# A change to a kernel

A Trainium2 kernel in raw Bass. Each change is traced through the code before it is run; then its result is given, and at the end why.

## The inputs

From the reference program:

~~~python
D_MODEL = 1024
BATCH = 1
SEQ = 1024
DEPTH = 1
CHUNK = 64
Q_BLOCK = 128
CONV_WIDTH = 512
CONV_GROUPS = 8
CONV_K = 3
MLA_HEADS = 4
QK_NOPE = 128
QK_ROPE = 64
QK_HEAD = QK_NOPE + QK_ROPE
V_HEAD = 128
Q_LORA = 384
KV_LORA = 256
MLA_WIDTH = MLA_HEADS * V_HEAD
ROPE_THETA = 10000.0
MIX_WIDTH = CONV_WIDTH + MLA_WIDTH
IN_PROJ = 3 * CONV_WIDTH + Q_LORA + KV_LORA + QK_ROPE
N_EXPERTS = 32
TOP_K = 4
D_FF = 1024
SWIGLU_LIMIT = 7.0
SWIGLU_ALPHA = 1.702
EPS = 1e-6
kernel_name = "hymba_conv_mla_moe_streaming_block"
_drawn_inputs = setup_inputs
def setup_inputs(seed: int = 0) -> dict:
    key = jax.random.key(seed)
    ks = jax.random.split(key, 18)
    def nrm(k, shape, scale):
        return jax.random.normal(k, shape, jnp.float32) * scale
    def gain(k, shape):
        return 1.0 + 0.02 * jax.random.normal(k, shape, jnp.float32)
    L = DEPTH
    return {
        "x": nrm(ks[0], (BATCH, SEQ, D_MODEL), 1.0),
        "norm_mix": gain(ks[1], (L, D_MODEL)),
        "w_in": nrm(ks[2], (L, D_MODEL, IN_PROJ), D_MODEL ** -0.5),
        "conv_w": nrm(ks[3], (L, CONV_K, CONV_WIDTH), CONV_K ** -0.5),
        "q_norm": gain(ks[4], (L, Q_LORA)),
        "w_uq": nrm(ks[5], (L, Q_LORA, MLA_HEADS * QK_HEAD), Q_LORA ** -0.5),
        "kv_norm": gain(ks[6], (L, KV_LORA)),
        "w_ukv": nrm(ks[7], (L, KV_LORA, MLA_HEADS * (QK_NOPE + V_HEAD)), KV_LORA ** -0.5),
        "q_head_norm": gain(ks[8], (L, QK_HEAD)),
        "k_head_norm": gain(ks[9], (L, QK_HEAD)),
        "w_o": nrm(ks[10], (L, MIX_WIDTH, D_MODEL), MIX_WIDTH ** -0.5),
        "norm_ffn": gain(ks[11], (L, D_MODEL)),
        "w_router": nrm(ks[12], (L, D_MODEL, N_EXPERTS), D_MODEL ** -0.5),
        "b_router": nrm(ks[13], (L, N_EXPERTS), 0.01),
        "w_gate_up": nrm(ks[14], (L, N_EXPERTS, D_MODEL, 2 * D_FF), D_MODEL ** -0.5),
        "b_gate_up": nrm(ks[15], (L, N_EXPERTS, 2 * D_FF), 0.02),
        "w_down": nrm(ks[16], (L, N_EXPERTS, D_FF, D_MODEL), D_FF ** -0.5),
        "b_down": nrm(ks[17], (L, N_EXPERTS, D_MODEL), 0.02),
    }
def setup_inputs(seed=0):
    import zlib
    import numpy as np
    out = dict(_drawn_inputs(seed))
    spreads = {}
    factors = {'q_norm': 5.887,
     'kv_norm': 4.949,
     'q_head_norm': 7.746,
     'k_head_norm': 8.0,
     'b_gate_up': 16.595,
     'b_down': 19.199,
     'norm_ffn': 4.252,
     'b_router': 5.422}
    for name, (base, spread) in spreads.items():
        noise = np.random.default_rng([zlib.crc32(name.encode()), seed]).standard_normal(out[name].shape)
        drawn = base * np.exp(spread * noise) if base else spread * noise
        out[name] = __import__('jax').numpy.asarray(drawn.astype(out[name].dtype))
    for name, factor in factors.items():
        out[name] = (out[name] * factor).astype(out[name].dtype)
    return out
~~~

## The kernel

This version passes the check below. Parts that the changes do not touch are left out, as marked.

~~~python
from contextlib import ExitStack, contextmanager
import numpy as np
import concourse.bass as bass
from concourse import mybir
ALU = mybir.AluOpType
ACT = mybir.ActivationFunctionType
AX_X = mybir.AxisListType.X
F32 = mybir.dt.float32
BF16 = mybir.dt.bfloat16
I32 = mybir.dt.int32
U32 = mybir.dt.uint32
P = 128
SEQ, D = 1024, 1024
NT = SEQ // P
KD = D // P
CONV, TAPS = 512, 3
NF = CONV // P
HEADS, NOPE, ROPE, VH = 4, 128, 64, 128
HALF = ROPE // 2
QKH = NOPE + ROPE
QL, KVL = 384, 256
LOW = QL + KVL + ROPE
IN_PROJ = 3 * CONV + LOW
QW, KVW = HEADS * QKH, HEADS * (NOPE + VH)
NCQ, NCKV = QL // P, KVL // P
E, TOPK, FF = 32, 4, 1024
LIMIT, ALPHA = 7.0, 1.702
EPS = 1e-6
THETA = 10000.0
CHUNK = 64
SCALE = 1.0 / QKH ** 0.5
NEG = -3.0e38
SLOTS = 160
G = SLOTS // 32
Q = P // 32
QD = D // Q
MAX_TILES = E + (SEQ * TOPK - E) // SLOTS
LEVELS = -(-SEQ // SLOTS)
GROUP = 6
GROUPS = -(-(MAX_TILES + 1) // GROUP)
TABLE = 68
WIDTHS = [P, P + 8, P + 20, SLOTS]
PIECES = 6
EARLY = 3
H_ROWS = 4
PIECE = 2048
NC = FF // P
HALVES = 2
NH = NC // HALVES
PART = 4
ROOM = LEVELS * SLOTS
LISTED = E * ROOM
def constants():
    tok = np.arange(SEQ, dtype=np.float32).reshape(NT, P)
    inv = (np.float32(THETA) ** (-np.arange(HALF, dtype=np.float32) / np.float32(HALF))).astype(np.float32)
    ang = (tok[:, :, None] * inv[None, None, :]).astype(np.float32)
    cos = np.cos(ang).astype(np.float32).transpose(1, 0, 2).reshape(P, NT * HALF)
    sin = np.sin(ang).astype(np.float32).transpose(1, 0, 2).reshape(P, NT * HALF)
    p = np.arange(P, dtype=np.float32)[:, None]
    lane = p % 32 + 32 * np.arange(G, dtype=np.float32)[None, :]
    parts = {
        "ident": np.eye(P, dtype=np.float32),
        "before": (p < np.arange(P, dtype=np.float32)[None, :]).astype(np.float32),
        "ones": np.ones((P, P), np.float32),
        "cos": cos, "sin": sin, "nsin": -sin,
        "expert": np.tile(np.arange(E, dtype=np.float32), (P, 1)),
        "padq": Q * (SEQ + lane) + p // 32,
        "quarter": p // 32,
        "tokp": p,
        "tokens": Q * (p + P * np.arange(NT, dtype=np.float32)[None, :]),
        "room": np.tile(np.arange(E, dtype=np.float32) * ROOM, (P, 1)),
        "eps": np.full((P, 1), EPS, np.float32),
    }
    at, where = 0, {}
    for name, a in parts.items():
        where[name] = (at, a.shape[1])
        at += a.shape[1]
    return np.ascontiguousarray(np.concatenate(list(parts.values()), 1).astype(np.float32)), where
def empty_lists():
    entry = np.zeros((LISTED, 2), np.uint32)
    entry[:, 0] = Q * (SEQ + np.arange(LISTED) % SLOTS)
    return entry
def schedule():
    steps = [("NX", 0), ("HNa", 0), ("HNb", 0)]
    units = NT * HEADS
    def unit(n):
        part = [("TPa", n)]
        if n + 1 < units and (n + 1) % HEADS:
            part.append(("S", n + 1))
        if n // HEADS >= 4:
            part.append(("TPb", n))
        part.append(("PV", n))
        if n + 1 < units and (n + 1) % HEADS:
            part.append(("EX", n + 1))
        return part
    for i in range(NT):
        new, old = HEADS * (i - 1), HEADS * (i - 2)
# ... lines 98 to 100 left out
        if i > 1:
            steps += unit(old + 2) + [("SC", old + 3)]
        steps.append(("C", i))
        if i > 1:
            steps.append(("TPa", old + 3))
        if i:
            steps.append(("QR", i - 1))
        if i > 1:
            steps += unit(old + 3)[1:]
        steps.append(("X", i))
        if i:
            steps += [("S", new), ("EX", new)]
        steps.append(("CT", i))
        if i:
            steps.append(("SC", new))
        steps.append(("BC", i))
        if i:
            steps += unit(new)
        if i + 1 < NT:
            steps.append(("HNa", i + 1))
        if i:
            steps.append(("SC", new + 1))
        steps.append(("UQ", i))
        if i + 1 < NT:
            steps.append(("HNb", i + 1))
        steps.append(("UKV", i))
        if i:
            steps += unit(new + 1) + [("SC", new + 2)]
    e = NT - 1
    b, z = HEADS * (e - 1), HEADS * e
    steps += unit(b + 2) + [("SC", b + 3), ("QQ", e), ("QK", e), ("TPa", b + 3), ("QR", e)] + unit(b + 3)[1:]
    steps += [("S", z), ("EX", z), ("SC", z), ("WO", 0)]
    steps += unit(z) + [("SC", z + 1), ("BT", 0), ("WO", 1), ("HA", 0)]
    steps += unit(z + 1) + [("SC", z + 2), ("WO", 2), ("HB", 0)]
    steps += unit(z + 2) + [("SC", z + 3), ("WO", 3)] + unit(z + 3)
    steps += [("WO", 4), ("RT", 0), ("HA", 1), ("HB", 1), ("WO", 5), ("RT", 1), ("HA", 2)]
    for i in range(3, e):
        steps += [("WO", 2 * i), ("HB", i - 1), ("WO", 2 * i + 1), ("RT", i - 1), ("HA", i)]
    return steps + [("HB", e - 1), ("RT", e - 1), ("WO", 2 * e), ("RK", e - 1), ("WO", 2 * e + 1),
                    ("HA", e), ("HB", e), ("RT", e), ("RK", e)]
@contextmanager
def expert_tiles(eng, used):
    with eng.Fori(0, GROUPS * GROUP, GROUP) as first:
        with eng.If(first < used):
            with eng.Fori(first, first + GROUP) as t:
                yield t
class Chain:
    def __init__(self, eng, sem, wait=None):
        self.wait, self.sem, self.base, self.n = wait or eng.wait_ge, sem, 0, 0
    def at(self, base):
        self.base, self.n = base, 0
    def link(self, ins):
        self.n += 1
        ins.then_inc(self.sem, 1)
        self.wait(self.sem, self.base + self.n)
def mid(ap, n):
    return ap.rearrange("p (o n) -> p o n", o=1).to_broadcast([ap.shape[0], n, ap.shape[1]])
def last(ap, n):
    return ap.rearrange("p (n o) -> p n o", o=1).to_broadcast([ap.shape[0], ap.shape[1], n])
def build(nc, I, out):
    consts_np, where = constants()
    NCONST = consts_np.shape[1]
    consts_dram = nc.inline_tensor(consts_np, name="shape_constants").ap()
    empty_dram = nc.inline_tensor(empty_lists(), name="empty_lists").ap()
    ctx = ExitStack()
    with ctx:
        def sb(name, shape, dt=F32):
            return ctx.enter_context(nc.sbuf_tensor(name, shape, dt))
        def sem(name):
            return ctx.enter_context(nc.semaphore(name))
        consts = sb("consts", [P, NCONST])
        K = {n: consts[:, a:a + w] for n, (a, w) in where.items()}
# ... lines 173 to 176 left out
        g_mix = sb("g_mix", [P, KD])
        g_q = sb("g_q", [P, NCQ + NCKV])
        taps = sb("taps", [P, TAPS, NF])
        gq_row = sb("gq_row", [P, QKH])
        gk_row = sb("gk_row", [P, QKH])
        stat = sb("stat", [P, 40])
        attn_stat = sb("attn_stat", [P, 144])
        gsum = sb("gsum", [P, 2])
        psum = ctx.enter_context(nc.psum_tensor("psum", [P, 8 * 512], F32))
        bank = [psum[:, b * 512:(b + 1) * 512] for b in range(8)]
        AREA = 51190
        area = sb("area", [P, AREA])
        def view(off, *dims):
            n = int(np.prod(dims))
            assert off + n <= AREA, (off, n)
            v = area[:, off:off + n]
            if len(dims) == 2:
                return v.rearrange("p (a b) -> p a b", a=dims[0])
            if len(dims) == 3:
                return v.rearrange("p (a b c) -> p a b c", a=dims[0], b=dims[1])
            return v
        o = 0
        def take(*dims):
            nonlocal o
            v = view(o, *dims)
            o += int(np.prod(dims))
            return v
        w_in = take(KD, IN_PROJ)
        w_uq = take(NCQ, QW)
        w_ukv = take(NCKV, KVW)
        xt, hnT = take(D), take(KD, P)
        WIDE_END = o
# ... lines 209 to 221 left out
        SMALL_END = o
        convT, attnT = take(NF, SEQ), take(HEADS, SEQ)
        KEYS = o
        kT_n, kT_r = take(HEADS, SEQ), take(HEADS // 2, SEQ)
        v_sb = take(NT, HEADS * VH)
# ... lines 227 to 229 left out
        ALL_END = o
# ... lines 231 to 237 left out
        MASK_END = o
# ... lines 239 to 275 left out
        hf_quarters = nc.dram_tensor("normed_rows", ((SEQ + SLOTS) * Q, QD), F32, kind="Internal").ap()
        acc_quarters = nc.dram_tensor("sum_rows", ((SEQ + SLOTS) * Q, QD), F32, kind="Internal").ap()
        lists = nc.dram_tensor("token_lists", (LISTED, 2), U32, kind="Internal").ap()
        hf_dram, acc_dram = (a.rearrange("(t q) n -> t (q n)", q=Q) for a in (hf_quarters, acc_quarters))
        acc_by_chunk = acc_quarters.rearrange("(t q) (d n) -> t d q n", q=Q, d=KD)
        x_rows = I["x"][0].rearrange("(t p) n -> t p n", p=P)
        w_in_v = I["w_in"][0].rearrange("(k p) n -> p k n", p=P)
        w_gu_v = I["w_gate_up"][0].rearrange("e (p k) n -> e p k n", p=P)
        w_dn_v = I["w_down"][0].rearrange("e (k p) n -> e p k n", p=P)
        consts_in, g_mix_in, small_in, x_in = sem("consts_in"), sem("g_mix_in"), sem("small_in"), sem("x_in")
        w_low_in, w_c_in, w_x_in, w_b_in, w_uq_in, w_ukv_in = (sem(n) for n in ("w_low_in", "w_c_in", "w_x_in", "w_b_in", "w_uq_in", "w_ukv_in"))
        x_sq, in_std, in_rstd, hn_ready = sem("x_sq"), sem("in_std"), sem("in_rstd"), sem("hn_ready")
        hn_turned, hnT_ready = sem("hn_turned"), sem("hnT_ready")
        low_done, c_sq, c_ready = sem("low_done"), sem("c_sq"), sem("c_ready")
        c_turned, cT_ready = sem("c_turned"), sem("cT_ready")
        cx_done, u_ready, y_ready, b_done, conv_done = sem("cx_done"), sem("u_ready"), sem("y_ready"), sem("b_done"), sem("conv_done")
        q_proj, kv_proj, q_sq, k_sq, v_ready = sem("q_proj"), sem("kv_proj"), sem("q_sq"), sem("k_sq"), sem("v_ready")
# ... lines 293 to 308 left out
        zero_ready, zero_out = sem("zero_ready"), sem("zero_out")
# ... lines 310 to 323 left out
        steps = schedule()
        def long_units(n):
            return max(0, n + 1 - 4 * HEADS)
        @block.sync
        def _(sp):
            sp.dma_start(xt, x_rows[0]).then_inc(x_in, 16)
            sp.dma_start(consts[:], consts_dram).then_inc(consts_in, 16)
            sp.dma_start(g_mix[:], I["norm_mix"][0].rearrange("(k p) -> p k", p=P), allow_slow_non_contiguous=True).then_inc(g_mix_in, 16)
            sp.dma_start(w_in[:, :, 3 * CONV:], w_in_v[:, :, 3 * CONV:]).then_inc(w_low_in, 16)
            sp.dma_start(g_q[:, 0:NCQ], I["q_norm"][0].rearrange("(k p) -> p k", p=P), allow_slow_non_contiguous=True).then_inc(small_in, 16)
            sp.dma_start(g_q[:, NCQ:], I["kv_norm"][0].rearrange("(k p) -> p k", p=P), allow_slow_non_contiguous=True).then_inc(small_in, 16)
            sp.dma_start(gq_row[:], I["q_head_norm"].to_broadcast([P, QKH])).then_inc(small_in, 16)
            sp.dma_start(gk_row[:], I["k_head_norm"].to_broadcast([P, QKH])).then_inc(small_in, 16)
            for j in range(TAPS):
                sp.dma_start(taps[:, j, :], I["conv_w"][0, j].rearrange("(k p) -> p k", p=P), allow_slow_non_contiguous=True).then_inc(small_in, 16)
            sp.dma_start(w_in[:, :, CONV:2 * CONV], w_in_v[:, :, CONV:2 * CONV]).then_inc(w_c_in, 16)
            sp.dma_start(w_in[:, :, 2 * CONV:3 * CONV], w_in_v[:, :, 2 * CONV:3 * CONV]).then_inc(w_x_in, 16)
            sp.dma_start(w_in[:, :, 0:CONV], w_in_v[:, :, 0:CONV]).then_inc(w_b_in, 16)
            sp.dma_start(w_uq, I["w_uq"][0].rearrange("(k p) n -> p k n", p=P)).then_inc(w_uq_in, 16)
            sp.dma_start(w_ukv, I["w_ukv"][0].rearrange("(k p) n -> p k n", p=P)).then_inc(w_ukv_in, 16)
            sp.wait_ge(b_done, NT)
            sp.dma_start(w_o, I["w_o"][0].rearrange("(k p) n -> p k n", p=P)).then_inc(w_o_in, 16)
            for i in range(H_ROWS):
                sp.dma_start(h_sb[i], x_rows[i]).then_inc(hx_in[i], 16)
            sp.dma_start(w_r, I["w_router"][0].rearrange("(k p) n -> p k n", p=P)).then_inc(w_r_in, 16)
            sp.dma_start(br_row, I["b_router"].to_broadcast([P, E])).then_inc(row_in, 16)
            sp.dma_start(g_ffn, I["norm_ffn"][0].rearrange("(k p) -> p k", p=P), allow_slow_non_contiguous=True).then_inc(row_in, 16)
            sp.dma_start(gf_row, I["norm_ffn"].to_broadcast([P, D])).then_inc(row_in, 16)
            def weights(e, h, piece, signal):
                if piece < 4:
                    col = h * (FF // 2) + (piece // 2) * FF
                    k = PART * (piece % 2)
                    src = w_gu_v[bass.ds(e, 1), :, k:k + PART, col:col + FF // 2]
                    dst = w_gu[piece]
                else:
                    k = h * NH + 2 * (piece - 4)
                    src = w_dn_v[bass.ds(e, 1), :, k:k + 2, :]
                    dst = w_dn[piece - 4]
                sp.dma_start(dst, src.rearrange("a p k n -> (a p) k n")).then_inc(signal, 16)
            def refill(e, t, h):
                for piece in range(PIECES):
                    half = 2 * (h - 1)
                    if piece == 0:
                        sp.wait_ge(lo_done, t * 4 + half + 1)
                    if piece == 1:
                        sp.wait_ge(gate_done, t * 4 + half + 2)
                    if piece == 2:
                        sp.wait_ge(lo_done, t * 4 + half + 2)
                    if piece == 3:
                        sp.wait_ge(up_done, t * 4 + half + 2)
                    if piece >= 4:
                        sp.wait_ge(down_done, t * 4 + half + piece - 3)
                    weights(e, h, piece, w_exp_in[piece])
            sp.wait_ge(qr_turned, NT)
# ... lines 378 to 419 left out
        def _(pool):
            g = nc.gpsimd
            def wait(sem, value):
                pool.wait_ge(sem, value)
                pool.sem_inc(pool_passed, 1)
            ch = Chain(pool, pool_chain, wait)
            g.memset(u[:, :, 0:TAPS - 1], 0.0).then_inc(zero_ready, 1)
            def rotate(x, heads, i, dst, tmp):
                x4 = x.rearrange("p h (s n) -> p h s n", s=2)
                t4 = tmp.rearrange("p (c h s n) -> p c h s n", c=2, h=heads, s=2)
                cs, sn, ns = (a[:, i:i + 1, :].to_broadcast([P, heads, HALF]) for a in (cosT, sinT, nsinT))
                d4 = dst.rearrange("p (h s n) -> p h s n", h=heads, s=2)
                g.tensor_tensor(t4[:, 0, :, 0, :], x4[:, :, 0, :], cs, ALU.mult)
                g.tensor_tensor(t4[:, 0, :, 1, :], x4[:, :, 1, :], cs, ALU.mult)
                g.tensor_tensor(t4[:, 1, :, 0, :], x4[:, :, 1, :], ns, ALU.mult)
                ch.link(g.tensor_tensor(t4[:, 1, :, 1, :], x4[:, :, 0, :], sn, ALU.mult))
                return g.tensor_tensor(dst, tmp[:, 0:heads * ROPE], tmp[:, heads * ROPE:2 * heads * ROPE], ALU.add)
            zeros = v_sb[:, 0:2, :].rearrange("p a n -> p (a n)")
            g.memset(zeros, 0.0).then_inc(zero_ready, 1)
            wait(zero_ready, 2)
            for dram in (hf_dram, acc_dram):
                pool.dma_start(dram[SEQ:SEQ + P, :], zeros).then_inc(zero_out, 16)
                pool.dma_start(dram[SEQ + P:, :], zeros[0:SLOTS - P, :]).then_inc(zero_out, 16)
            pool.dma_start(lists.rearrange("(p n) c -> p (n c)", p=P),
                           empty_dram.rearrange("(p n) c -> p (n c)", p=P)).then_inc(empty_in, 16)
            wait(consts_in, 16)
            wait(small_in, 16 * 7)
            for kind, i in steps:
                if kind == "LOW":
                    wait(c_ready, i * 3 + 3)
                    if i:
                        wait(k_rot_ready, i)
                        wait(q_rot_ready, i)
                    kp3 = cn[:, QL + KVL:LOW].rearrange("p (h n) -> p h n", h=1)
                    rotate(kp3, 1, i, kp_rot, kp_t).then_inc(kp_ready, 1)
                if kind == "X":
                    wait(u_ready, i + 1)
                    if i:
                        wait(conv_done, i)
                    ch.link(g.tensor_tensor(conv_y, u[:, :, 0:P], last(taps[:, 0, :], P), ALU.mult))
                    ch.link(g.tensor_tensor(conv_t, u[:, :, 1:P + 1], last(taps[:, 1, :], P), ALU.mult))
# ... lines 461 to 464 left out
                if kind == "UQ":
                    wait(y_ready, i + 1)
                    wait(q_normed, i * HEADS + HEADS)
                    if i:
                        wait(qr_turned, i)
                    rotate(q_raw[:, :, NOPE:], HEADS, i, q_rot, rope_t).then_inc(q_rot_ready, 1)
            wait(empty_in, 16)
            for n in range(NT):
                wait(place_ready, n + 1)
                for k in range(TOPK):
                    g.indirect_dma_start(lists, bass.IndirectOffsetOnAxis(ap=put4[:, n, k:k + 1], axis=0),
                                         entries[:, n, k, :], None).then_inc(listed, 16)
            wait(tables_ready, 1)
            wait(zero_out, 16 * 4)
            pool.sem_inc(rows_free, 1)
            def gather(t):
                col = t + 1
                wait(list_in, t * 16 * Q + 16 * Q)
                g.tensor_tensor(pick, listing[:, :, 0], quarter, ALU.add).then_inc(pick_ready, 1)
                g.tensor_tensor(row_q[:, bass.ds(col * G, G)], listing[:, :, 0], quarter, ALU.add)
                g.tensor_copy(gate_q[:, bass.ds(col * G, G)], listed_gates).then_inc(list_read, 1)
                wait(pick_ready, t + 2)
                for k in range(G):
                    g.indirect_dma_start(xg[:, k, :], None, hf_quarters, bass.IndirectOffsetOnAxis(
                        ap=pick[:, k:k + 1], axis=0)).then_inc(gathered, 16)
            def scatter(col):
                wait(rows_ready, col * G + G)
                g.tensor_copy(put, row_q[:, bass.ds(col * G, G)]).then_inc(put_ready, 1)
                wait(put_ready, col + 1)
                for k in range(G):
                    g.indirect_dma_start(acc_quarters, bass.IndirectOffsetOnAxis(ap=put[:, k:k + 1], axis=0),
                                         rows[:, k, :], None, compute_op=ALU.add).then_inc(scattered, 16)
                wait(scattered, col * 16 * G + 16 * G)
                pool.sem_inc(rows_free, 1)
            n_tiles = pool.value_load(n_i[0:1, 0:1], min_val=1, max_val=MAX_TILES)
            wait(h_out, 16 * Q * NT)
            wait(hf_out, 16 * NT)
            g.tensor_copy(quarter, K["quarter"].to_broadcast([P, G])).then_inc(pick_ready, 1)
            wait(pick_ready, 1)
            gather(0)
            g.tensor_copy(row_q[:, 0:G], K["padq"])
            g.memset(gate_q[:, 0:G], 0.0)
            g.memset(outT, 0.0).then_inc(zero_ready, 1)
            with expert_tiles(pool, n_tiles + 1) as t:
                with pool.If(t < n_tiles):
                    wait(gathered, t * 16 * G + 16 * G)
                    wait(xT_ready, t + 1)
                    gather(t + 1)
                    scatter(t)
                with pool.Else():
                    with pool.If(t < n_tiles + 1):
                        scatter(t)
        @block.scalar
        def _(act):
            A = nc.scalar.activation
            act.wait_ge(consts_in, 16)
            eps = K["eps"]
            in_ms, in_sd, rstd_x = stat[:, 0:3], stat[:, 3:6], stat[:, 6:7]
            kp_ss = stat[:, 9:10]
            hs, hsd = stat[:, 10:18], stat[:, 18:26]
            mx, sm = attn_stat[:, 0:32], attn_stat[:, 32:64]
            ms_h, sd_h = attn_stat[:, 96:104], attn_stat[:, 104:112]
            nm, = (attn_stat[:, 120:128],)
            ms_first, ms_eps = attn_stat[:, 128:136], attn_stat[:, 136:144]
            def scale_x(j):
                act.wait_ge(in_rstd, j + 1)
                A(xt, xt, ACT.Copy, scale=rstd_x).then_inc(hn_ready, 1)
            for kind, n in steps:
                if kind == "NX":
                    act.wait_ge(x_in, 16)
                    A(squares, xt, ACT.Square, scale=1.0 / D ** 0.5, accum_out=in_ms[:, 0:1]).then_inc(x_sq, 1)
                    act.wait_ge(x_sq, 1)
                    A(in_sd[:, 0:1], in_ms[:, 0:1], ACT.Sqrt, bias=eps).then_inc(in_std, 1)
                    scale_x(0)
                if kind == "HNb" and n + 1 < NT:
                    act.wait_ge(hn_turned, 2 * n + 2)
                    act.dma_start(xt, x_rows[n + 1]).then_inc(x_in, 16)
                if kind == "LOW":
                    if n:
                        act.wait_ge(kv_proj, n)
                        act.wait_ge(kp_ready, n)
                    if n + 1 < NT:
                        act.wait_ge(x_in, n * 16 + 32)
                        A(squares, xt, ACT.Square, scale=1.0 / D ** 0.5, accum_out=in_ms[:, 0:1]).then_inc(x_sq, 1)
                        act.wait_ge(x_sq, n + 2)
# ... lines 550 to 556 left out
                    act.wait_ge(c_sq, n * 3 + 3)
                    A(in_sd, in_ms, ACT.Sqrt, bias=eps).then_inc(in_std, 1)
                if kind == "C" and n + 1 < NT:
                    scale_x(n + 1)
# ... lines 561 to 568 left out
                if kind == "UQ":
# ... lines 570 to 572 left out
                    for h in range(HEADS):
                        A(q_raw[:, h, :], bank[2 + h // 2][:, (h % 2) * QKH:(h % 2) * QKH + QKH], ACT.Square,
                          accum_out=hs[:, h:h + 1]).then_inc(q_sq, 1)
                    act.wait_ge(q_sq, n * HEADS + HEADS)
                    A(hsd[:, 0:HEADS], hs[:, 0:HEADS], ACT.Sqrt, scale=1.0 / QKH, bias=eps).then_inc(q_std, 1)
                if kind == "UKV":
                    act.wait_ge(kv_proj, n + 1)
                    for h in range(HEADS):
                        A(k_nope[:, h, :], bank[h // 2][:, (h % 2) * 256:(h % 2) * 256 + NOPE], ACT.Square,
                          accum_out=hs[:, HEADS + h:HEADS + h + 1]).then_inc(k_sq, 1)
                    if n == 0:
                        act.wait_ge(zero_out, 16 * 4)
                    for c in range(2):
                        src = bank[c].rearrange("p (h s n) -> p h s n", h=2, s=2)[:, :, 1, :]
                        dst = v_sb[:, n, c * 256:(c + 1) * 256].rearrange("p (h n) -> p h n", h=2)
                        A(dst, src, ACT.Copy).then_inc(v_ready, 1)
                    act.wait_ge(k_sum, n + 1)
                    A(hsd[:, HEADS:], hs[:, HEADS:], ACT.Sqrt, scale=1.0 / QKH, bias=eps).then_inc(k_std, 1)
                if kind == "EX":
                    L = (n // HEADS + 1) * P
# ... lines 593 to 616 left out
                if kind == "WO":
# ... lines 618 to 624 left out
                    if c == 0:
                        act.wait_ge(h_sq, 3 * i + 1)
                        A(ms_eps[:, i:i + 1], ms_first[:, i:i + 1], ACT.Identity, bias=eps).then_inc(h_sq, 1)
                        if i == NT - 1:
                            A(sd_h[:, i:i + 1], ms_first[:, i:i + 1], ACT.Sqrt, bias=eps)
                    else:
                        act.wait_ge(h_sq, 3 * i + 3)
                        A(sd_h[:, i:i + 1], ms_h[:, i:i + 1], ACT.Sqrt, bias=ms_eps[:, i:i + 1]).then_inc(h_std, 1)
                if kind == "RT":
                    act.wait_ge(top_ready, n + 1)
# ... lines 635 to 637 left out
            def load_list(t):
                at = act.value_load(lo_i[0:1, bass.ds(t, 1)], min_val=0, max_val=LISTED - SLOTS)
                rows_of = lists[bass.ds(at, SLOTS), :].rearrange("(g j) c -> j g c", j=32)
                for q in range(Q):
                    act.dma_start(listing[32 * q:32 * q + 32, :, :], rows_of).then_inc(list_in, 16)
            def sigmoid(m, j):
                act.wait_ge(gate_read, m * NH + NH + 2 * j + 2)
                A(sg[:, 2 * j:2 * j + 2, :], g_c[:, 2 * j:2 * j + 2, :], ACT.Sigmoid, scale=ALPHA).then_inc(sig_ready, 1)
            def flush_rows(col):
                for k in range(G):
                    act.wait_ge(rows_turned, col * G + k + 1)
                    A(rows[:, k, :], rows[:, k, :], ACT.Copy,
                      scale=gate_q[:, bass.ds(col * G + k, 1)]).then_inc(rows_ready, 1)
# ... lines 651 to 672 left out
        def _(pe):
            mm, tr = nc.tensor.matmul, nc.tensor.transpose
            pe.wait_ge(consts_in, 16)
            def channels(bk, col):
                for f in range(NF):
                    for k in range(KD):
                        ins = mm(bk[:, f * P:(f + 1) * P], w_in[:, k, col + f * P:col + (f + 1) * P], hnT[:, k, :],
                                 start=(k == 0), stop=(k == KD - 1))
                return ins
            def rank_of(n, dst):
                pe.wait_ge(mask_ready, n + 1)
                ins = mm(dst, K["before"], mask[:, n, :], start=True, stop=(n == 0))
                if n:
                    ins = mm(dst, ones, cums[:, n, :], start=False, stop=True)
                return ins
            def turn(bk, parts):
                for k, part in enumerate(parts):
                    ins = tr(bk[:, k * P:(k + 1) * P], part, ident)
                return ins
            for kind, n in steps:
# ... lines 693 to 697 left out
                if kind == "HNb":
                    if n:
                        pe.wait_ge(hnT_ready, 2 * n + 1)
                    turn(bank[1 if n else 2], [xt[:, (4 + k) * P:(5 + k) * P] for k in range(4)]).then_inc(hn_turned, 1)
                if kind == "LOW":
                    pe.wait_ge(hnT_ready, 2 * n + 2)
                    if n == 0:
                        pe.wait_ge(w_low_in, 16)
                    else:
                        pe.wait_ge(q_normed, n * HEADS)
                    for k in range(KD):
                        mm(bank[2][:, 0:QL], hnT[:, k, :], w_in[:, k, 3 * CONV:3 * CONV + QL],
                           start=(k == 0), stop=(k == KD - 1))
                    for k in range(KD):
                        ins = mm(bank[3][:, 0:KVL + ROPE], hnT[:, k, :], w_in[:, k, 3 * CONV + QL:],
                                 start=(k == 0), stop=(k == KD - 1))
                    ins.then_inc(low_done, 1)
                if kind == "QQ":
                    pe.wait_ge(v_ready, n * 2 + 2)
                    pe.wait_ge(k_normed, n * HEADS + HEADS)
                    turn(bank[0], [q_raw[:, h, 0:NOPE] for h in range(HEADS)]).then_inc(qq_turned, 1)
                if kind == "QK":
# ... lines 720 to 725 left out
                if kind == "C":
                    if n == 0:
                        pe.wait_ge(w_c_in, 16)
                    else:
                        pe.wait_ge(qn_ready, n)
                    channels(bank[0], CONV)
                if kind == "X":
                    if n == 0:
                        pe.wait_ge(w_x_in, 16)
                        pe.wait_ge(hnT_ready, 2)
                    else:
                        pe.wait_ge(qr_ready, 2 * n)
                    channels(bank[1], 2 * CONV).then_inc(cx_done, 1)
                if kind == "CT":
                    pe.wait_ge(c_ready, n * 3 + 3)
                    turn(bank[2], [cn[:, c * P:(c + 1) * P] for c in range(NCQ)])
                    turn(bank[3], [cn[:, QL + c * P:QL + (c + 1) * P] for c in range(NCKV)]).then_inc(c_turned, 1)
                if kind == "BC":
                    if n == 0:
                        pe.wait_ge(w_b_in, 16)
                    pe.wait_ge(u_ready, n + 1)
                    channels(bank[0], 0).then_inc(b_done, 1)
                if kind == "UQ":
                    if n == 0:
                        pe.wait_ge(w_uq_in, 16)
                    pe.wait_ge(cT_ready, n * 2 + 2)
                    for c in range(2):
# ... lines 753 to 756 left out
                if kind == "UKV":
                    if n == 0:
                        pe.wait_ge(w_ukv_in, 16)
                    pe.wait_ge(conv_done, n + 1)
                    if n + 1 < NT:
# ... lines 762 to 853 left out
                if kind == "RK":
                    rank_of(n, bank[4 + n - (NT - 2)][:, 0:E]).then_inc(rank_mm, 1)
            mm(bank[6][:, 0:E], ones, cums[:, NT, :], start=True, stop=True).then_inc(rank_mm, 1)
            pe.wait_ge(tab_ready, 1)
            for c, col in enumerate((0, 3, 2)):
# ... lines 859 to 876 left out
            def down(m, q, width):
                pe.wait_ge(w_exp_in[4 + q], m * 16 + 16)
                if q == 0:
                    pe.wait_ge(outT_ready, m * 8 + 8)
                pe.wait_ge(act_ready, m * 2 + q + 1)
                for kk in range(2):
                    for d in range(KD):
                        ins = mm(bank[4 + d // 3][:, (d % 3) * SLOTS:(d % 3) * SLOTS + width],
                                 w_dn[q][:, kk, d * P:(d + 1) * P], actT[:, 2 * q + kk, 0:width],
                                 start=(q == 0 and kk == 0 and d % 3 == 0), stop=(q == 1 and kk == 1),
                                 skip_group_check=True)
                ins.then_inc(down_done, 1)
            pe.wait_ge(tables_ready, 1)
            n_tiles = pe.value_load(n_i[0:1, 0:1], min_val=1, max_val=MAX_TILES)
            def expert_tile(t, width):
                with pe.Fori(t * HALVES, t * HALVES + HALVES) as m:
                    gate_up(m, 0, width)
                    gate_up(m, 1, width)
                    for q in range(2):
                        down(m, q, width)
# ... lines 897 to 902 left out
                    def narrowest(widths):
                        if len(widths) > 1:
                            with pe.If(tokens < widths[0] + 1):
                                expert_tile(t, widths[0])
                            with pe.Else():
                                narrowest(widths[1:])
                        else:
                            expert_tile(t, widths[0])
                    narrowest(WIDTHS)
        @block.vector
        def _(dve):
            V = nc.vector
            ch = Chain(dve, dve_chain)
            dve.wait_ge(consts_in, 16)
            dve.wait_ge(g_mix_in, 16)
            in_sd, in_rs, kp_ss = stat[:, 3:6], stat[:, 6:9], stat[:, 9:10]
            hs, hsd, hrs = stat[:, 10:18], stat[:, 18:26], stat[:, 26:34]
# ... lines 920 to 922 left out
            def hnT_out(j, c, src):
                dve.wait_ge(hn_turned, 2 * j + c + 1)
                V.tensor_tensor(hnT[:, 4 * c:4 * c + 4, :], src.rearrange("p (k n) -> p k n", k=4),
                                last(g_mix[:, 4 * c:4 * c + 4], P), ALU.mult).then_inc(hnT_ready, 1)
            def places(n):
                for k in range(TOPK):
                    ins = V.scalar_tensor_tensor(picked[:, k, :], K["expert"], idxf[:, n, k:k + 1], rank_at,
                                                 ALU.is_equal, ALU.mult)
                ch.link(ins)
                ch.link(V.tensor_reduce(place, picked, AX_X, ALU.add))
                V.tensor_copy(put4[:, n, :], place).then_inc(place_ready, 1)
            for kind, n in steps:
# ... lines 935 to 941 left out
                if kind == "LOW":
                    if n == 0:
                        dve.wait_ge(small_in, 16 * 7)
                    dve.wait_ge(in_std, n + 2)
                    V.reciprocal(in_rs, in_sd).then_inc(in_rstd, 1)
                    dve.wait_ge(in_rstd, n + 2)
                    V.tensor_scalar(cn[:, 0:QL], bank[2][:, 0:QL], in_rs[:, 1:2], None, ALU.mult).then_inc(c_ready, 1)
                    V.tensor_scalar(cn[:, QL:QL + KVL], bank[3][:, 0:KVL], in_rs[:, 2:3], None, ALU.mult).then_inc(c_ready, 1)
                    V.tensor_tensor(cn[:, QL + KVL:], bank[3][:, KVL:KVL + ROPE], gk_row[:, NOPE:], ALU.mult).then_inc(c_ready, 1)
                if kind == "QK":
                    dve.wait_ge(kk_turned, n + 1)
# ... lines 953 to 962 left out
                if kind == "CT":
# ... lines 964 to 966 left out
                    V.tensor_tensor(cT[:, 0:NCQ, :], bank[2][:, 0:QL].rearrange("p (k n) -> p k n", k=NCQ),
                                    last(g_q[:, 0:NCQ], P), ALU.mult).then_inc(cT_ready, 1)
                    V.tensor_tensor(cT[:, NCQ:, :], bank[3][:, 0:KVL].rearrange("p (k n) -> p k n", k=NCKV),
                                    last(g_q[:, NCQ:], P), ALU.mult).then_inc(cT_ready, 1)
                if kind == "BC":
                    dve.wait_ge(b_done, n + 1)
# ... lines 973 to 975 left out
                if kind == "UQ":
                    dve.wait_ge(q_std, n + 1)
                    ch.link(V.reciprocal(hrs[:, 0:HEADS], hsd[:, 0:HEADS]))
                    for h in range(HEADS):
                        V.scalar_tensor_tensor(q_raw[:, h, :], bank[2 + h // 2][:, (h % 2) * QKH:(h % 2) * QKH + QKH],
                                               hrs[:, h:h + 1], gq_row[:], ALU.mult, ALU.mult).then_inc(q_normed, 1)
                if kind == "UKV":
                    dve.wait_ge(k_sq, n * HEADS + HEADS)
# ... lines 984 to 992 left out
                    V.tensor_tensor(k_rot.rearrange("p (h n) -> p h n", h=HEADS), mid(kp_rot, HEADS),
                                    last(hrs[:, HEADS:], ROPE), ALU.mult).then_inc(k_rot_ready, 1)
                if kind == "S":
                    L = (n // HEADS + 1) * P
# ... lines 997 to 1001 left out
                if kind == "SC":
                    L = (n // HEADS + 1) * P
                    dve.wait_ge(exp_done, n + 1)
                    ch.link(V.reciprocal(rs[:, n:n + 1], sm[:, n:n + 1]))
                    V.tensor_scalar(prob[:, 0:L], prob[:, 0:L], rs[:, n:n + 1], None, ALU.mult).then_inc(p_ready, 1)
                if kind == "PV":
                    i, h = n // HEADS, n % HEADS
                    dve.wait_ge(pv_done, n + 1)
                    V.tensor_copy(attnT[:, h, i * P:(i + 1) * P], bank[7][:, 0:P]).then_inc(o_ready, 1)
                    if n == NT * HEADS - 1:
                        V.memset(bank[5][0:CHUNK, 512 - CHUNK:512], 0.0)
                if kind == "BT":
                    dve.wait_ge(bias_turned, 1)
                    V.tensor_copy(bguT, bank[2].rearrange("p (c e) -> p c e", e=E)).then_inc(bias_ready, 1)
                    V.tensor_copy(bdT, bank[3][:, 0:KD * E].rearrange("p (c e) -> p c e", e=E)).then_inc(bias_ready, 1)
                    V.memset(cums[:, 0, :], 0.0)
                    V.tensor_copy(entries[:, :, :, 0], last(K["tokens"], TOPK))
                    dve.wait_ge(w_r_in, 16)
                    dve.wait_ge(row_in, 16 * 3)
                    V.tensor_tensor(w_r, w_r, last(g_ffn, E), ALU.mult).then_inc(w_r_ready, 1)
                if kind == "HB":
                    dve.wait_ge(hb_turned, n + 1)
                    if n:
# ... lines 1025 to 1098 left out
            D_LINKS = 2 * HALVES * 2
# ... lines 1100 to 1102 left out
            def xT_out(t):
                dve.wait_ge(gathered, t * 16 * G + 16 * G)
                for k in range(G):
                    ins = V.transpose(xT[:, :, 32 * k:32 * k + 32], xg[:, k, :].rearrange("p (r c) -> p c r", c=KD))
                ins.then_inc(xT_ready, 1)
            def rows_out(col):
                dve.wait_ge(outT_ready, col * 16 + 8)
                dve.wait_ge(rows_free, col + 1)
                for k in range(G):
                    V.transpose(rows[:, k, :].rearrange("p (d n) -> p d n", d=KD),
                                outT[:, :, 32 * k:32 * k + 32]).then_inc(rows_turned, 1)
            def clamp_gate(t, h, e, j):
                dve.wait_ge(gate_done, t * 4 + 2 * h + j + 1)
                for c in (2 * j, 2 * j + 1):
                    V.tensor_scalar(g_c[:, c, :], bank[j][:, (c % 2) * SLOTS:(c % 2 + 1) * SLOTS],
                                    bguT[:, NH * h + c, bass.ds(e, 1)], LIMIT, ALU.add, ALU.min).then_inc(gate_read, 1)
            def gated(t, h, j):
                dve.wait_ge(gate_read, t * 8 + NH * h + NH + 2 * j + 2)
                dve.wait_ge(sig_ready, t * 4 + 2 * h + j + 1)
                ch.link(V.tensor_tensor(gs_t[:, 2 * j:2 * j + 2, :], g_c[:, 2 * j:2 * j + 2, :], sg[:, 2 * j:2 * j + 2, :],
                                        ALU.mult))
            def product(t, h, e, j):
                dve.wait_ge(up_done, t * 4 + 2 * h + j + 1)
                for c in (0, 1):
                    V.tensor_scalar(u_c[:, c, :], bank[2 + j][:, c * SLOTS:(c + 1) * SLOTS],
                                    bguT[:, NC + NH * h + 2 * j + c, bass.ds(e, 1)], -LIMIT,
                                    ALU.add, ALU.max).then_inc(up_read, 1)
                dve.wait_ge(up_read, t * 8 + NH * h + NH + 2 * j + 2)
                ch.link(V.tensor_scalar(u2_t, u_c, LIMIT, 1.0, ALU.min, ALU.add))
                V.tensor_tensor(actT[:, 2 * j:2 * j + 2, :], u2_t, gs_t[:, 2 * j:2 * j + 2, :], ALU.mult).then_inc(act_ready, 1)
            def sum_halves(t):
                dve.wait_ge(down_done, t * 4 + 4)
                dve.wait_ge(outT_ready, t * 16 + 16)
                for b in range(3):
                    n = min(3, KD - 3 * b)
                    part = outT[:, 3 * b:3 * b + n, :]
                    V.tensor_tensor(part, part, bank[4 + b][:, 0:n * SLOTS].rearrange("p (d s) -> p d s", d=n),
                                    ALU.add).then_inc(outT_ready, n)
# ... lines 1141 to 1160 left out
_INS = ["x", "norm_mix", "w_in", "conv_w", "q_norm", "w_uq", "kv_norm", "w_ukv", "q_head_norm", "k_head_norm",
        "w_o", "norm_ffn", "w_router", "b_router", "w_gate_up", "b_gate_up", "w_down", "b_down"]
def kernel(**inputs):
# ... lines 1164 to 1168 left out
    for name in _INS:
        a = _np.ascontiguousarray(inputs[name])
        arrays[f"in_{name}"] = a
        args[name] = nc.dram_tensor(f"in_{name}", a.shape, mybir.dt.from_np(a.dtype), kind="ExternalInput").ap()
    out = nc.dram_tensor("out_0", (1, SEQ, D), F32, kind="ExternalOutput").ap()
# ... lines 1174 to 1177 left out
~~~

## The check

Each version is built for the chip and then run in the instruction-level simulator with its race detector on. The run must end, and the outputs must be finite and agree with the reference within bounds. A version can fail by a data race, a semaphore race, a deadlock, NaN or inf, wrong values, a read of memory that it has not written, or a refusal by the build. The simulator fills memory that was never written with NaN and refuses most reads of bytes that still belong to an earlier tile.

## Change 1, to the kernel above

~~~diff
--- before.py
+++ after.py
@@ -60,6 +60,7 @@
     lane = p % 32 + 32 * np.arange(G, dtype=np.float32)[None, :]
     parts = {
         "ident": np.eye(P, dtype=np.float32),
+        "eps": np.full((P, 1), EPS, np.float32),
         "before": (p < np.arange(P, dtype=np.float32)[None, :]).astype(np.float32),
         "ones": np.ones((P, P), np.float32),
         "cos": cos, "sin": sin, "nsin": -sin,
@@ -69,7 +70,6 @@
         "tokp": p,
         "tokens": Q * (p + P * np.arange(NT, dtype=np.float32)[None, :]),
         "room": np.tile(np.arange(E, dtype=np.float32) * ROOM, (P, 1)),
-        "eps": np.full((P, 1), EPS, np.float32),
     }
     at, where = 0, {}
     for name, a in parts.items():
@@ -106,8 +106,10 @@
         if i:
             steps.append(("QR", i - 1))
         if i > 1:
-            steps += unit(old + 3)[1:]
+            steps += unit(old + 3)[1:-1]
         steps.append(("X", i))
+        if i > 1:
+            steps.append(("PV", old + 3))
         if i:
             steps += [("S", new), ("EX", new)]
         steps.append(("CT", i))
@@ -115,15 +117,16 @@
             steps.append(("SC", new))
         steps.append(("BC", i))
         if i:
-            steps += unit(new)
+            steps.append(("TPa", new))
         if i + 1 < NT:
             steps.append(("HNa", i + 1))
         if i:
-            steps.append(("SC", new + 1))
-        steps.append(("UQ", i))
+            steps += unit(new)[1:]
         if i + 1 < NT:
             steps.append(("HNb", i + 1))
-        steps.append(("UKV", i))
+        if i:
+            steps.append(("SC", new + 1))
+        steps += [("UQ", i), ("UKV", i)]
         if i:
             steps += unit(new + 1) + [("SC", new + 2)]
     e = NT - 1
@@ -133,9 +136,9 @@
     steps += unit(z) + [("SC", z + 1), ("BT", 0), ("WO", 1), ("HA", 0)]
     steps += unit(z + 1) + [("SC", z + 2), ("WO", 2), ("HB", 0)]
     steps += unit(z + 2) + [("SC", z + 3), ("WO", 3)] + unit(z + 3)
-    steps += [("WO", 4), ("RT", 0), ("HA", 1), ("HB", 1), ("WO", 5), ("RT", 1), ("HA", 2)]
+    steps += [("WO", 4), ("RT", 0), ("HA", 1), ("HB", 1), ("RT", 1), ("WO", 5), ("HA", 2)]
     for i in range(3, e):
-        steps += [("WO", 2 * i), ("HB", i - 1), ("WO", 2 * i + 1), ("RT", i - 1), ("HA", i)]
+        steps += [("WO", 2 * i), ("HB", i - 1), ("RT", i - 1), ("WO", 2 * i + 1), ("HA", i)]
     return steps + [("HB", e - 1), ("RT", e - 1), ("WO", 2 * e), ("RK", e - 1), ("WO", 2 * e + 1),
                     ("HA", e), ("HB", e), ("RT", e), ("RK", e)]
 @contextmanager
@@ -282,8 +285,10 @@
         w_in_v = I["w_in"][0].rearrange("(k p) n -> p k n", p=P)
         w_gu_v = I["w_gate_up"][0].rearrange("e (p k) n -> e p k n", p=P)
         w_dn_v = I["w_down"][0].rearrange("e (k p) n -> e p k n", p=P)
-        consts_in, g_mix_in, small_in, x_in = sem("consts_in"), sem("g_mix_in"), sem("small_in"), sem("x_in")
-        w_low_in, w_c_in, w_x_in, w_b_in, w_uq_in, w_ukv_in = (sem(n) for n in ("w_low_in", "w_c_in", "w_x_in", "w_b_in", "w_uq_in", "w_ukv_in"))
+        consts_in, rest_in, warm_ready = sem("consts_in"), sem("rest_in"), sem("warm_ready")
+        g_mix_in, small_in, x_in = sem("g_mix_in"), sem("small_in"), sem("x_in")
+        w_low_in = [sem(f"w_low_in{half}") for half in range(2)]
+        w_c_in, w_x_in, w_b_in, w_uq_in, w_ukv_in = (sem(n) for n in ("w_c_in", "w_x_in", "w_b_in", "w_uq_in", "w_ukv_in"))
         x_sq, in_std, in_rstd, hn_ready = sem("x_sq"), sem("in_std"), sem("in_rstd"), sem("hn_ready")
         hn_turned, hnT_ready = sem("hn_turned"), sem("hnT_ready")
         low_done, c_sq, c_ready = sem("low_done"), sem("c_sq"), sem("c_ready")
@@ -327,15 +332,10 @@
         @block.sync
         def _(sp):
             sp.dma_start(xt, x_rows[0]).then_inc(x_in, 16)
-            sp.dma_start(consts[:], consts_dram).then_inc(consts_in, 16)
-            sp.dma_start(g_mix[:], I["norm_mix"][0].rearrange("(k p) -> p k", p=P), allow_slow_non_contiguous=True).then_inc(g_mix_in, 16)
-            sp.dma_start(w_in[:, :, 3 * CONV:], w_in_v[:, :, 3 * CONV:]).then_inc(w_low_in, 16)
-            sp.dma_start(g_q[:, 0:NCQ], I["q_norm"][0].rearrange("(k p) -> p k", p=P), allow_slow_non_contiguous=True).then_inc(small_in, 16)
-            sp.dma_start(g_q[:, NCQ:], I["kv_norm"][0].rearrange("(k p) -> p k", p=P), allow_slow_non_contiguous=True).then_inc(small_in, 16)
-            sp.dma_start(gq_row[:], I["q_head_norm"].to_broadcast([P, QKH])).then_inc(small_in, 16)
-            sp.dma_start(gk_row[:], I["k_head_norm"].to_broadcast([P, QKH])).then_inc(small_in, 16)
-            for j in range(TAPS):
-                sp.dma_start(taps[:, j, :], I["conv_w"][0, j].rearrange("(k p) -> p k", p=P), allow_slow_non_contiguous=True).then_inc(small_in, 16)
+            sp.dma_start(consts[:, 0:P + 1], consts_dram[:, 0:P + 1]).then_inc(consts_in, 16)
+            for k in (0, KD // 2):
+                sp.dma_start(w_in[:, k:k + KD // 2, 3 * CONV:], w_in_v[:, k:k + KD // 2, 3 * CONV:]).then_inc(w_low_in[2 * k // KD], 16)
+            sp.dma_start(consts[:, P + 1:], consts_dram[:, P + 1:]).then_inc(rest_in, 16)
             sp.dma_start(w_in[:, :, CONV:2 * CONV], w_in_v[:, :, CONV:2 * CONV]).then_inc(w_c_in, 16)
             sp.dma_start(w_in[:, :, 2 * CONV:3 * CONV], w_in_v[:, :, 2 * CONV:3 * CONV]).then_inc(w_x_in, 16)
             sp.dma_start(w_in[:, :, 0:CONV], w_in_v[:, :, 0:CONV]).then_inc(w_b_in, 16)
@@ -423,6 +423,7 @@
                 pool.wait_ge(sem, value)
                 pool.sem_inc(pool_passed, 1)
             ch = Chain(pool, pool_chain, wait)
+            g.memset(stat[:, 39:40], 0.0).then_inc(warm_ready, 1)
             g.memset(u[:, :, 0:TAPS - 1], 0.0).then_inc(zero_ready, 1)
             def rotate(x, heads, i, dst, tmp):
                 x4 = x.rearrange("p h (s n) -> p h s n", s=2)
@@ -434,15 +435,22 @@
                 g.tensor_tensor(t4[:, 1, :, 0, :], x4[:, :, 1, :], ns, ALU.mult)
                 ch.link(g.tensor_tensor(t4[:, 1, :, 1, :], x4[:, :, 0, :], sn, ALU.mult))
                 return g.tensor_tensor(dst, tmp[:, 0:heads * ROPE], tmp[:, heads * ROPE:2 * heads * ROPE], ALU.add)
-            zeros = v_sb[:, 0:2, :].rearrange("p a n -> p (a n)")
+            zeros = attnT[:, HEADS - 1, :]
             g.memset(zeros, 0.0).then_inc(zero_ready, 1)
             wait(zero_ready, 2)
+            pool.dma_start(g_q[:, 0:NCQ], I["q_norm"][0].rearrange("(k p) -> p k", p=P), allow_slow_non_contiguous=True).then_inc(small_in, 16)
+            pool.dma_start(g_q[:, NCQ:], I["kv_norm"][0].rearrange("(k p) -> p k", p=P), allow_slow_non_contiguous=True).then_inc(small_in, 16)
+            pool.dma_start(gq_row[:], I["q_head_norm"].to_broadcast([P, QKH])).then_inc(small_in, 16)
+            pool.dma_start(gk_row[:], I["k_head_norm"].to_broadcast([P, QKH])).then_inc(small_in, 16)
+            for j in range(TAPS):
+                pool.dma_start(taps[:, j, :], I["conv_w"][0, j].rearrange("(k p) -> p k", p=P), allow_slow_non_contiguous=True).then_inc(small_in, 16)
+            wait(w_ukv_in, 16)
             for dram in (hf_dram, acc_dram):
                 pool.dma_start(dram[SEQ:SEQ + P, :], zeros).then_inc(zero_out, 16)
                 pool.dma_start(dram[SEQ + P:, :], zeros[0:SLOTS - P, :]).then_inc(zero_out, 16)
             pool.dma_start(lists.rearrange("(p n) c -> p (n c)", p=P),
                            empty_dram.rearrange("(p n) c -> p (n c)", p=P)).then_inc(empty_in, 16)
-            wait(consts_in, 16)
+            wait(rest_in, 16)
             wait(small_in, 16 * 7)
             for kind, i in steps:
                 if kind == "LOW":
@@ -517,6 +525,9 @@
         @block.scalar
         def _(act):
             A = nc.scalar.activation
+            act.dma_start(g_mix[:], I["norm_mix"][0].rearrange("(k p) -> p k", p=P), allow_slow_non_contiguous=True).then_inc(g_mix_in, 16)
+            act.wait_ge(warm_ready, 1)
+            A(stat[:, 38:39], stat[:, 39:40], ACT.Sqrt)
             act.wait_ge(consts_in, 16)
             eps = K["eps"]
             in_ms, in_sd, rstd_x = stat[:, 0:3], stat[:, 3:6], stat[:, 6:7]
@@ -580,8 +591,6 @@
                     for h in range(HEADS):
                         A(k_nope[:, h, :], bank[h // 2][:, (h % 2) * 256:(h % 2) * 256 + NOPE], ACT.Square,
                           accum_out=hs[:, HEADS + h:HEADS + h + 1]).then_inc(k_sq, 1)
-                    if n == 0:
-                        act.wait_ge(zero_out, 16 * 4)
                     for c in range(2):
                         src = bank[c].rearrange("p (h s n) -> p h s n", h=2, s=2)[:, :, 1, :]
                         dst = v_sb[:, n, c * 256:(c + 1) * 256].rearrange("p (h n) -> p h n", h=2)
@@ -680,6 +689,8 @@
                                  start=(k == 0), stop=(k == KD - 1))
                 return ins
             def rank_of(n, dst):
+                if n == 0:
+                    pe.wait_ge(rest_in, 16)
                 pe.wait_ge(mask_ready, n + 1)
                 ins = mm(dst, K["before"], mask[:, n, :], start=True, stop=(n == 0))
                 if n:
@@ -701,16 +712,15 @@
                     turn(bank[1 if n else 2], [xt[:, (4 + k) * P:(5 + k) * P] for k in range(4)]).then_inc(hn_turned, 1)
                 if kind == "LOW":
                     pe.wait_ge(hnT_ready, 2 * n + 2)
-                    if n == 0:
-                        pe.wait_ge(w_low_in, 16)
-                    else:
+                    if n:
                         pe.wait_ge(q_normed, n * HEADS)
-                    for k in range(KD):
-                        mm(bank[2][:, 0:QL], hnT[:, k, :], w_in[:, k, 3 * CONV:3 * CONV + QL],
-                           start=(k == 0), stop=(k == KD - 1))
-                    for k in range(KD):
-                        ins = mm(bank[3][:, 0:KVL + ROPE], hnT[:, k, :], w_in[:, k, 3 * CONV + QL:],
-                                 start=(k == 0), stop=(k == KD - 1))
+                    for half in range(2):
+                        if n == 0:
+                            pe.wait_ge(w_low_in[half], 16)
+                        for bk, a, b in ((bank[2], 0, QL), (bank[3], QL, LOW)):
+                            for k in range(4 * half, 4 * half + 4):
+                                ins = mm(bk[:, 0:b - a], hnT[:, k, :], w_in[:, k, 3 * CONV + a:3 * CONV + b],
+                                         start=(k == 0), stop=(k == KD - 1))
                     ins.then_inc(low_done, 1)
                 if kind == "QQ":
                     pe.wait_ge(v_ready, n * 2 + 2)
@@ -1006,6 +1016,8 @@
                     V.tensor_scalar(prob[:, 0:L], prob[:, 0:L], rs[:, n:n + 1], None, ALU.mult).then_inc(p_ready, 1)
                 if kind == "PV":
                     i, h = n // HEADS, n % HEADS
+                    if n == HEADS - 1:
+                        dve.wait_ge(zero_out, 16 * 4)
                     dve.wait_ge(pv_done, n + 1)
                     V.tensor_copy(attnT[:, h, i * P:(i + 1) * P], bank[7][:, 0:P]).then_inc(o_ready, 1)
                     if n == NT * HEADS - 1:
@@ -1015,6 +1027,7 @@
                     V.tensor_copy(bguT, bank[2].rearrange("p (c e) -> p c e", e=E)).then_inc(bias_ready, 1)
                     V.tensor_copy(bdT, bank[3][:, 0:KD * E].rearrange("p (c e) -> p c e", e=E)).then_inc(bias_ready, 1)
                     V.memset(cums[:, 0, :], 0.0)
+                    dve.wait_ge(rest_in, 16)
                     V.tensor_copy(entries[:, :, :, 0], last(K["tokens"], TOPK))
                     dve.wait_ge(w_r_in, 16)
                     dve.wait_ge(row_in, 16 * 3)
~~~

### Trace

1. The diff, hunk by hunk.
 - `constants()`: `eps` moves to column 128, right after `ident`; every other offset rises by one.
 - `schedule()`: `PV(old+3)` moves behind `X(i)`; `HNa(i+1)` goes between `TPa(new)` and the rest of that unit; `HNb(i+1)` and then `SC(new+1)` come ahead of `UQ(i)`; in the tail `RT(i-1)` moves ahead of `WO(2i+1)`.
 - Semaphores: new `rest_in` and `warm_ready`; `w_low_in` becomes a list of two.
 - SP: consts in two DMAs, low weights in two; `g_mix`, `g_q`, the gain rows and `taps` leave SP.
 - Pool: memset of `stat[:, 39:40]`; `zeros` moves from `v_sb` to `attnT[:, 3, :]`; seven small DMAs; a wait on `w_ukv_in`; `rest_in` replaces `consts_in`.
 - ACT: `g_mix` DMA, a warming Sqrt into `stat[:, 38:39]`, and the `zero_out` wait removed.
 - PE: `rest_in` wait in `rank_of(0)`; LOW splits k into halves over banks 2 and 3.
 - DVE: `zero_out` wait at PV 3, `rest_in` wait in BT.

2. Constants. `consts[:, 0:P + 1]` holds columns 0..128, which is `ident` (0..127) and `eps` (128). The second DMA holds 129 to the end. Both sides use the same slices and `where` is computed from the same dict. ACT reads `K["eps"]` and PE reads the identity after `consts_in` 16, so each finds its bytes landed.

3. Who reads the remainder before `rest_in`? Pool reads cos and sin in `rotate`, after `wait(rest_in, 16)`; `padq` and `quarter` come later on the same queue. DVE reads `K["tokens"]` in BT directly after `dve.wait_ge(rest_in, 16)`; `K["expert"]` in `places` needs routing results, and routing comes after BT in the step list. PE reads `K["before"]` behind the wait in `rank_of` at n = 0, and `ones` in the printed lines at n ≥ 1 or after the loop. A possible earlier use of `ones` in lines 762-853 is not printed and is not assumed.

4. Low weights. k = 0 gives index 0 and k = 4 gives 2*4//8 = 1, so each semaphore gets one 16. PE at n = 0 waits `w_low_in[0]`, runs k = 0..3 in bank 2 and then bank 3, waits `w_low_in[1]`, runs k = 4..7 in both. Start falls on k = 0 and stop on k = 7. Are two open groups a hazard? The Trainium skill says that a starting matmul clears the written-bits of its own 2 KiB bank only; banks 2 and 3 differ, so bank 3's start leaves bank 2's sum alone. Widths are 384 and 320, below 512, and the column slices 3*CONV+0..384 and +384..704 match the removed ones. `ins` is the last bank-3 matmul; the skill states that matmuls complete in program order, so `low_done` covers both banks. For n ≥ 1 the `q_normed` wait remains.

5. Small inputs. `small_in` gets 2 + 2 + 3 = 7 increments of 16, and the waiters ask for 16 * 7, so no partial sum can satisfy them. Pool issues the seven after `zero_ready` 2, which its own two memsets supply. `g_mix_in` gets 16 from ACT's queue, and DVE waits for it before its steps.

6. Warm-up. Pool writes `stat[:, 39:40]`, ACT waits `warm_ready` 1, then writes the square root of 0 to column 38. Printed views of `stat` end at column 33 (`hrs` is 26:34). Nothing printed touches 38 or 39, and no NaN enters because the source is written first.

7. The zero source. `attnT[:, HEADS - 1, :]` is [128, 1024], matching `dram[SEQ:SEQ + P, :]`; 32 rows serve the rest of the 160. The old ACT wait protected `v_sb`, which no longer holds zeros, so its removal frees nothing still in use. The new owner of those bytes is DVE's PV copy at h = 3: n = 3 first. There `dve.wait_ge(zero_out, 16 * 4)` asks for all four DMAs, so the full count orders their reads before the write; n = 7, 11 and so on follow on DVE. Heads 0..2 write other rows of `attnT`. Whether an unprinted buffer overlays `attnT` early cannot be seen; the printed `take` gives it its own range.

8. Can the new `wait(w_ukv_in, 16)` close a cycle? SP issues that DMA before its first wait, `b_done`, so it needs no engine. Pool then issues zeros and lists, and `zero_out` reaches 64 without DVE. The extra wait raises `pool_passed` by one; no printed line waits on that semaphore.

9. `PV(old+3)` after `X(i)`. Take i = 2: old = 0, unit(3) is TPa 3, PV 3, since 4 % 4 = 0 drops S and EX. `[1:-1]` is empty, then X 2, PV 3, S 4. At i = 7 old = 20, unit(23) is TPa, TPb, PV; TPb stays ahead of X. Does X need PV? PE's X waits `qr_ready` 2n, supplied by QR before it, and writes bank 1; PV ends in bank 7. Pool's X waits `u_ready` and `conv_done`, neither fed by PV. PE, ACT, DVE and Pool walk the same list, and PV still precedes S(new), so per-unit counts keep their order.

10. HN moves. For i = 1 (new = 0) the order is BC 1, TPa 0, HNa 2, S 1, PV 0, EX 1, HNb 2, SC 1, UQ 1, UKV 1. HNa's transposes read `xt` scaled at C 1. Does the rewrite of `hnT` collide with BC's read? DVE waits `b_done` 2 at BC 1, ahead of HNa, so it is safe. PE's HNb waits `hnT_ready` 5, the count after HNa 2 is copied out, then writes bank 1. UKV's bank pair is reached after HNb, as before; its extra wait under `if n + 1 < NT` is partly unprinted. UQ uses banks 2 and 3, apart from bank 1.

11. ACT at HNb 2 waits `hn_turned` 6. PE reaches it after HNa, S 1 and PV 0, which need earlier work of DVE and ACT only; EX 1 sits ahead of HNb on ACT. SC 1 on DVE waits `exp_done`, fed by that EX. No edge points forward. The refill gives `x_in` 16 for row 3, and LOW 2 waits 2*16 + 32 = 64, the four loads of rows 0..3.

12. RT before WO. The tail becomes HB 1, RT 1, WO 5, HA 2, then WO 6, HB 2, RT 2, WO 7, HA 3. ACT's RT waits `top_ready` n + 1, which DVE produces in RT from row n's HB. That row's WO, HA and HB all precede it. WO(2i+1) on ACT waits `h_sq` 3i + 3, row i's own count, which RT(i-1) does not feed. The unchanged ending already places RT(e-1) straight after HB(e-1). PE's waits for banks in WO and RT are left out.

13. Weighing. No printed line yields a failure. The riskiest new access is DVE's write of `attnT[:, 3, :]` over the zero source, closed by the full `zero_out` count at n = 3; next is PE's HNb in bank 1 ahead of UQ, closed by `hnT_ready` 2n + 1. What remains open is unprinted bank waits in the reordered steps, where a race would be the likeliest fault. The forecast is a pass.

Verdict before the run: it passes the check (chance of passing: 82 in 100).

### Result

The version passed the check. It also gave the right result on a Trainium2 chip.

## Why change 1 passed

A near version failed with a semaphore race:

~~~text
SemaphoreRace: PE (I-2021) waits for semaphore $106 w_low_in >= 16, which can be met by SP (I-54) (incremented it to 16) and also by SP (I-55) (incremented it to 32): on hardware the wait may pass after either.
~~~

From that version to this one:

~~~diff
--- before.py
+++ after.py
@@ -288,5 +288,6 @@
         consts_in, rest_in, warm_ready = sem("consts_in"), sem("rest_in"), sem("warm_ready")
         g_mix_in, small_in, x_in = sem("g_mix_in"), sem("small_in"), sem("x_in")
-        w_low_in, w_c_in, w_x_in, w_b_in, w_uq_in, w_ukv_in = (sem(n) for n in ("w_low_in", "w_c_in", "w_x_in", "w_b_in", "w_uq_in", "w_ukv_in"))
+        w_low_in = [sem(f"w_low_in{half}") for half in range(2)]
+        w_c_in, w_x_in, w_b_in, w_uq_in, w_ukv_in = (sem(n) for n in ("w_c_in", "w_x_in", "w_b_in", "w_uq_in", "w_ukv_in"))
         x_sq, in_std, in_rstd, hn_ready = sem("x_sq"), sem("in_std"), sem("in_rstd"), sem("hn_ready")
         hn_turned, hnT_ready = sem("hn_turned"), sem("hnT_ready")
@@ -334,5 +335,5 @@
             sp.dma_start(consts[:, 0:P + 1], consts_dram[:, 0:P + 1]).then_inc(consts_in, 16)
             for k in (0, KD // 2):
-                sp.dma_start(w_in[:, k:k + KD // 2, 3 * CONV:], w_in_v[:, k:k + KD // 2, 3 * CONV:]).then_inc(w_low_in, 16)
+                sp.dma_start(w_in[:, k:k + KD // 2, 3 * CONV:], w_in_v[:, k:k + KD // 2, 3 * CONV:]).then_inc(w_low_in[2 * k // KD], 16)
             sp.dma_start(consts[:, P + 1:], consts_dram[:, P + 1:]).then_inc(rest_in, 16)
             sp.dma_start(w_in[:, :, CONV:2 * CONV], w_in_v[:, :, CONV:2 * CONV]).then_inc(w_c_in, 16)
@@ -716,5 +717,5 @@
                     for half in range(2):
                         if n == 0:
-                            pe.wait_ge(w_low_in, 16 * (half + 1))
+                            pe.wait_ge(w_low_in[half], 16)
                         for bk, a, b in ((bank[2], 0, QL), (bank[3], QL, LOW)):
                             for k in range(4 * half, 4 * half + 4):
~~~

The place most easily broken is the split of the low-weight load. SP now issues it as two DMAs, and PE starts k = 0..3 when only the first must have landed.

The line that keeps it right is `.then_inc(w_low_in[2 * k // KD], 16)` with `pe.wait_ge(w_low_in[half], 16)`. Index 0 for k = 0 and 1 for k = 4 give each semaphore one 16, so each wait has one producer.

In the near version both DMAs incremented one `w_low_in` and PE waited `16 * (half + 1)`. The message says that the wait for 16 "can be met by SP (I-54)" and "also by SP (I-55)", so the first wait does not prove that the half with k = 0..3 is in `w_in`.

The deciding rule comes from the message. The Trainium skill agrees on DMA: a transfer finishes on up to 16 engines independently, so increments of two DMAs in flight on one semaphore can add up to 16 before the first has landed. It asks for one semaphore per in-flight slot. The near version's effect on a chip: not run.

The reused zero source also holds: `dve.wait_ge(zero_out, 16 * 4)` precedes the first overwrite of `attnT[:, HEADS - 1, :]`, at n = 3.

The trace in hindsight. The forecast was right. Step 4 decided it: "each semaphore gets one 16", from 2*4//8 = 1. It checked that count but did not name a shared semaphore as the danger; step 13 ranked the `attnT` overwrite first.

Step 1 is false in "every other offset rises by one": `ident` stays at 0, and only `before` through `room` rise by one. Nothing rested on it.

Recounted and right: 64 for `zero_out` and for `x_in` at LOW 2, 6 for `hn_turned`, 5 for `hnT_ready`, 7 * 16 for `small_in`.

Steps 3, 7, 10 and 12 left doubts over unprinted lines: uses of `ones`, an overlay of `attnT`, and the bank waits of UKV, WO and RT. The simulator pass found no fault there, and the chip result was right.

To carry over. When one DMA is split so that a consumer can start on the first part, check that each part has its own semaphore, unless the other part's increments are ordered after the wait or after the increments that the wait counts: without such an order, a wait for 16 on a shared one can be met by the other part's increments.
